# A change to a kernel

A Trainium2 kernel in Tile for eight cores. Each change is traced through the code before it is run; then its result is given, and at the end why.

## The inputs

From the reference program:

~~~python
D_MODEL = 1024
BATCH = 1
SEQ = 1024
DEPTH = 1
D_FF = 2816
POOL_WIDTH = D_MODEL // 2
POOL_WINDOWS = (2, 4, 8, 16)
N_POOL_GROUPS = len(POOL_WINDOWS)
POOL_GROUP = POOL_WIDTH // N_POOL_GROUPS
N_SB_HEADS = 8
SB_HEAD_DIM = 64
SB_WIDTH = N_SB_HEADS * SB_HEAD_DIM
Q_BLOCK = 128
IN_WIDTH = POOL_WIDTH + 3 * SB_WIDTH + 2 * D_MODEL
RMS_EPS = 1e-6
kernel_name = "macaron_pool_stickbreaking_gated_hybrid"
_drawn_inputs = setup_float32
def setup_float32(seed: int = 0) -> dict:
    key = jax.random.key(0)
    ks = jax.random.split(key, 20)
    f32 = jnp.float32
    def w(k, shape, fan_in):
        return jax.random.normal(k, shape, f32) * (fan_in ** -0.5)
    def gain(k, shape):
        return 1.0 + 0.05 * jax.random.normal(k, shape, f32)
    L = DEPTH
    return {
        "x": jax.random.normal(ks[0], (BATCH, SEQ, D_MODEL), f32),
        "ffn1_norm": gain(ks[1], (L, D_MODEL)),
        "ffn1_w_gate_up": w(ks[2], (L, D_MODEL, 2 * D_FF), D_MODEL),
        "ffn1_w_down": w(ks[3], (L, D_FF, D_MODEL), D_FF),
        "mix_norm": gain(ks[4], (L, D_MODEL)),
        "w_in": w(ks[5], (L, D_MODEL, IN_WIDTH), D_MODEL),
        "pool_w_group": w(ks[6], (L, N_POOL_GROUPS, POOL_GROUP, POOL_GROUP), POOL_GROUP),
        "pool_scale": gain(ks[7], (L, POOL_WIDTH)),
        "w_branch_pool": w(ks[8], (L, POOL_WIDTH, D_MODEL), POOL_WIDTH),
        "w_branch_attn": w(ks[9], (L, SB_WIDTH, D_MODEL), SB_WIDTH),
        "w_out": w(ks[10], (L, D_MODEL, D_MODEL), D_MODEL),
        "ffn2_norm": gain(ks[11], (L, D_MODEL)),
        "ffn2_w_gate_up": w(ks[12], (L, D_MODEL, 2 * D_FF), D_MODEL),
        "ffn2_w_down": w(ks[13], (L, D_FF, D_MODEL), D_FF),
        "final_norm": gain(ks[14], (D_MODEL,)),
    }
def setup_float32(seed=0):
    import zlib
    import numpy as np
    out = dict(_drawn_inputs(seed))
    spreads = {}
    factors = {'pool_scale': 2.817, 'ffn2_norm': 3.247}
    for name, (base, spread) in spreads.items():
        noise = np.random.default_rng([zlib.crc32(name.encode()), seed]).standard_normal(out[name].shape)
        drawn = base * np.exp(spread * noise) if base else spread * noise
        out[name] = __import__('jax').numpy.asarray(drawn.astype(out[name].dtype))
    for name, factor in factors.items():
        out[name] = (out[name] * factor).astype(out[name].dtype)
    return out
def setup_inputs():
    return {k: jnp.asarray(v).astype(jnp.bfloat16) for k, v in setup_float32(0).items()}
~~~

## The kernel

This version passes the check below.

~~~python
import contextlib
import ml_dtypes
import numpy as np
import concourse.bass as bass
from concourse import mybir
from concourse.libnrt import PhysicalAddress, get_dma_mask_from_physical, logical_to_physical_core_id
BF = mybir.dt.bfloat16
F32 = mybir.dt.float32
ACT = mybir.ActivationFunctionType
ALU = mybir.AluOpType
P = 128
EPS = 1e-6
FF = 1408
CH = [(0, 512), (512, 512), (1024, 384)]
WINDOWS = (2, 4, 8, 16)
def input_shard_spec():
    return {
        "x": (None, ("core_a", "core_b"), None),
        "ffn1_w_down": (None, "hbm", None),
        "ffn2_w_down": (None, "hbm", None),
    }
def _consts():
    i = np.arange(P)
    ident = np.eye(P, dtype=np.float32)
    negt = -(i[:, None] >= i[None, :]).astype(np.float32)
    negone = -np.ones((P, P), np.float32)
    strict = (i[:, None] < i[None, :])
    mask01 = strict.astype(np.float32)
    maskadd = np.where(strict, 0.0, -1e30).astype(np.float32)
    sq = np.concatenate([ident, negt, negone, mask01, maskadd], axis=1)
    band = np.zeros((8, P, 4, P), np.float32)
    halo = np.zeros((8, 16, 4, P), np.float32)
    for r in range(8):
        for g, w in enumerate(WINDOWS):
            for s in range(P):
                pos = r * P + s
                cnt = min(pos + 1, w)
                for d in range(w):
                    if pos - d < 0:
                        break
                    if s - d >= 0:
                        band[r, s - d, g, s] += 1.0 / cnt
                    else:
                        halo[r, 16 + s - d, g, s] += 1.0 / cnt
                band[r, s, g, s] -= 1.0
    bf = ml_dtypes.bfloat16
    return sq.astype(bf), band.reshape(8, P, 512).astype(bf), halo.reshape(8, 16, 512).astype(bf)
def _peer(arm, rank):
    me = arm.logical % 8
    node = arm.node_id_4
    src = logical_to_physical_core_id(arm.logical, node)
    dst = logical_to_physical_core_id(arm.logical - me + rank, node)
    pa = PhysicalAddress.from_phys(dst)
    return pa, get_dma_mask_from_physical(src, dst)
def _fan(arm, per=2):
    me = arm.logical % 8
    taken, out = 0, {}
    order = sorted(range(8), key=lambda r: bin(_peer(arm, r)[1]).count("1"))
    for r in order:
        pa, mask = _peer(arm, r)
        free = mask & ~taken
        es = [e for e in range(16) if free >> e & 1][:per]
        assert len(es) == per
        m = sum(1 << e for e in es)
        taken |= m
        out[r] = (pa, m)
    return out
def kernel(tc, ins, outs):
    nc = tc.nc
    E = mybir.EngineType
    sq_np, band_np, halo_np = _consts()
    sq_d = nc.inline_tensor(sq_np, name="csq")
    band_d = nc.inline_tensor(band_np, name="cband")
    halo_d = nc.inline_tensor(halo_np, name="chalo")
    out = outs[0]
    ORDERED = {E.PE, E.SP, E.Pool}
    es = contextlib.ExitStack()
    with es:
        cp = es.enter_context(tc.sbuf_pool(name="cp", bufs=1))
        wp = es.enter_context(tc.sbuf_pool(name="wp", bufs=12))
        rp = es.enter_context(tc.sbuf_pool(name="rp", bufs=8))
        sb = es.enter_context(tc.sbuf_pool(name="sb", bufs=2))
        ps = es.enter_context(tc.psum_pool(name="ps", bufs=2))
        def mm_tile(name):
            return ps.tile([P, 512], F32, name=name, tag="mm", bufs=4)
        def tr_tile(name):
            return ps.tile([P, 8, P], BF, name=name, tag="tr", bufs=2)
        def acc_tile(name):
            return ps.tile([P, 512], F32, name=name, tag="acc", bufs=2)
        rx1 = cp.tile([P, 1024], BF, name="rx1")
        qkr = cp.tile([P, 8, 256], BF, name="qkr")
        vr = cp.tile([P, 8, P], BF, name="vr")
        hal = cp.tile([P, 512], BF, name="hal")
        otr = cp.tile([P, 4, P], BF, name="otr")
        u2 = cp.tile([P, 2, 8, P], BF, name="u2")
        r2p = cp.tile([P, 1], F32, name="r2p")
        rx2 = cp.tile([P, 1024], BF, name="rx2")
        every = cp.tile([P, 7, 1024], BF, name="every")
        csq = cp.tile([P, 5, P], BF, name="csq_s")
        ident, negt, negone, mask01, maskadd = (csq[:, k, :] for k in range(5))
        sq_v = sq_d[:, :].rearrange("p (a b) -> p a b", a=5)
        xs = [rp.tile([P, 1024], BF, name=f"xs{t}", tag="t2") for t in range(2)]
        nc.scalar.dma_start(out=csq[:, 0:1, :], in_=sq_v[:, 0:1, :])
        nc.sync.dma_start(out=xs[0][:], in_=ins["x"][0, 0:P, :])
        nc.scalar.dma_start(out=xs[1][:], in_=ins["x"][0, P:2 * P, :])
        grow = cp.tile([28, P], BF, name="grow")
        nc.scalar.dma_start(out=grow[0:8, :], in_=ins["ffn1_norm"][0].rearrange("(a p) -> a p", p=P))
        pid = nc.sync.partition_id()
        j = pid % 2
        neghalf = cp.tile([P, 2], F32, name="neghalf")
        nc.gpsimd.memset(neghalf[:], -0.5)
        warm = cp.tile([P, 1], F32, name="warm")
        nc.scalar.activation(warm[:], neghalf[:, 0:1], ACT.Silu)
        nc.vector.memset(qkr[64:P, :, :], 0.0)
        nc.vector.memset(vr[:, :, 64:P], 0.0)
        nc.vector.memset(hal[:], 0.0)
        S_RX1, S_QK, S_V, S_HAL, S_OT, S_U2, S_R2, S_RX2, S_OUT = range(9)
        cc = es.enter_context(tc.collective(
            replica_groups=[list(range(8))],
            shared_outs=[t[:] for t in (rx1, qkr, vr, hal, otr, u2, r2p, rx2, every)],
            sems=S_OUT + 7,
        ))
        es.enter_context(tc.manual_schedule(engines=ORDERED))
        jt = nc.tensor.partition_id() % 2
        def after(dma, *sources):
            for s in sources:
                tc.add_manual_dep(dma.ins, s.ins.name, mybir.DependencyInfo(
                    mybir.DependencyClass.Sync, mybir.DependencyReason.DATA), reason="load behind an exchange")
        def load_gu(n, c, which, pieces=1):
            o, w = CH[c]
            t = wp.tile([P, 8, w], BF, name=f"w{which}{c}_{n}", tag="w")
            col = j * FF + (2 * FF if which == "u" else 0) + o
            src = ins[f"ffn{n}_w_gate_up"][0, :, bass.ds(col, w)].rearrange("(k p) n -> p k n", p=P)
            s = 8 // pieces
            d = [nc.sync.dma_start(out=t[:, a * s:a * s + s, :], in_=src[:, a * s:a * s + s, :]) for a in range(pieces)]
            return t, d[0]
        def load_rows(name, ap, a, b):
            t = wp.tile([P, b - a, 1024], BF, name=name, tag="w")
            d = nc.sync.dma_start(out=t[:], in_=ap.rearrange("(k p) n -> p k n", p=P)[:, a:b, :])
            return t, d
        def load_in(nm, o):
            t = wp.tile([P, 8, 512], BF, name=f"win_{nm}", tag="w")
            d = nc.sync.dma_start(out=t[:], in_=ins["w_in"][0].rearrange("(k p) n -> p k n", p=P)[:, :, o:o + 512])
            return t, d
        DN = ((0, 4), (4, 8), (8, 11))
        wgu, wd = {1: [], 2: []}, {1: [], 2: []}
        wgu[1].append((load_gu(1, 0, "g", 4)[0], load_gu(1, 0, "u", 4)[0]))
        wgu[1].append((load_gu(1, 1, "g", 2)[0], load_gu(1, 1, "u", 2)[0]))
        for a, nm in ((1, "mix_norm"), (2, "ffn2_norm")):
            nc.sync.dma_start(out=grow[8 * a:8 * a + 8, :], in_=ins[nm][0].rearrange("(a p) -> a p", p=P))
        nc.sync.dma_start(out=grow[24:28, :], in_=ins["pool_scale"][0].rearrange("(a p) -> a p", p=P))
        nc.sync.dma_start(out=csq[:, 1:5, :], in_=sq_v[:, 1:5, :])
        xo = cp.tile([P, 1024], BF, name="xo")
        nc.sync.dma_start(out=xo[:], in_=ins["x"][0, bass.ds(j * P, P), :])
        band = cp.tile([P, 4, P], BF, name="band")
        nc.sync.dma_start(out=band[:], in_=band_d[bass.ds(pid, 1), :, :].rearrange("o p (g s) -> (o p) g s", g=4))
        halo = cp.tile([P, 4, P], BF, name="halo")
        nc.vector.memset(halo[:], 0.0)
        nc.sync.dma_start(out=halo[0:16, :, :], in_=halo_d[bass.ds(pid, 1), :, :].rearrange("o p (g s) -> (o p) g s", g=4))
        wgr = cp.tile([P, 4, P], BF, name="wgr")
        nc.sync.dma_start(out=wgr[:], in_=ins["pool_w_group"][0].rearrange("g c d -> c g d"))
        wgu[1].append((load_gu(1, 2, "g")[0], load_gu(1, 2, "u")[0]))
        for a, b in DN:
            wd[1].append(load_rows(f"wd{a}_1", ins["ffn1_w_down"][0], a, b)[0])
        win = {}
        win["k"] = load_in("k", 1024)[0]
        win["q"] = load_in("q", 512)[0]
        mark = cp.tile([P, 8], F32, name="mark")
        marks = []
        def send(fn, engines=(E.Pool,)):
            for arm in tc.SwitchCoreId(list(engines), n=256):
                fn(arm)
            if E.SP not in engines:
                n = len(marks)
                marks.append(nc.gpsimd.memset(mark[:, n:n + 1], 0.0))
                return marks[-1]
        def to_pair(arm, dst, src, sem, one=False):
            pa, mask = _peer(arm, (arm.logical % 8) ^ 1)
            cc.remote_dma(dst, src, remote_sem=cc.sems[sem], pid=pa.pnc, routing_id=pa.rid, dma_engine_mask=1 if one else mask)
        gT = cp.tile([P, 28], F32, name="gT")
        id32 = cp.tile([P, P], F32, name="id32")
        nc.vector.tensor_copy(id32[:], ident)
        class Rms:
            def __init__(self, name):
                self.ss = sb.tile([P, 4], F32, name="ss")
                self.name, self.n, self.ms = name, 0, None
            def add(self, hb, lo, hi):
                junk = sb.tile([P, 512], BF, name="junk", bufs=1)
                nc.scalar.activation(junk[:, 0:hi - lo], hb[:, lo:hi], ACT.Square, scale=1.0 / 32.0, accum_out=self.ss[:, self.n:self.n + 1])
                ms = sb.tile([P, 1], F32, name="ms", bufs=4)
                if self.ms is None:
                    nc.vector.tensor_scalar(ms[:], self.ss[:, 0:1], EPS, None, op0=ALU.add)
                else:
                    nc.vector.tensor_tensor(ms[:], self.ms[:], self.ss[:, self.n:self.n + 1], op=ALU.add)
                self.n += 1
                self.ms = ms
            def done(self):
                r = cp.tile([P, 1], F32, name=self.name)
                nc.gpsimd.tensor_tensor(r[:], self.ms[:], neghalf[:, 0:1], op=ALU.pow)
                return r
        def spread(r, out):
            a = acc_tile("rb")
            nc.tensor.matmul(a[:, 0:P], lhsT=r[:, 0:1].to_broadcast([P, P]), rhs=id32[:], start=True, stop=True)
            nc.scalar.copy(out, a[:, 0:P])
        class Flip:
            def __init__(self, hb, g0, uT):
                self.hb, self.g0, self.uT = hb, g0, uT
                self.tp = {}
            def pe(self, *groups):
                for ks in groups:
                    tp = tr_tile("tp")
                    for i, k in enumerate(ks):
                        nc.tensor.transpose(tp[:, i, :], self.hb[:, k * P:(k + 1) * P], ident)
                        self.tp[k] = (tp, i)
            def act(self, ks):
                for k in ks:
                    tp, i = self.tp[k]
                    nc.scalar.activation(self.uT[:, k, :], tp[:, i, :], ACT.Copy, scale=gT[:, self.g0 + k:self.g0 + k + 1])
            def dve(self, ks):
                tp, i = self.tp[ks[0]]
                a, n = ks[0], len(ks)
                g = gT[:, self.g0 + a:self.g0 + a + n].unsqueeze(2).to_broadcast([P, n, P])
                nc.vector.tensor_tensor(self.uT[:, a:a + n, :], tp[:, i:i + n, :], g, op=ALU.mult)
        class Ffn:
            def __init__(self, n, uT, rb):
                self.n, self.uT, self.rb = n, uT, rb
                self.hT = sb.tile([P, 11, 2, P], BF, name="hT", tag="wide", bufs=1)
            def bank(self):
                return mm_tile("gu")
            def mm(self, bank, which, c, b, ks, ts=slice(0, 2), joint=False):
                w = wgu[self.n][c][which]
                out = bank[:].rearrange("p (w t n) -> p w t n", w=2, t=2)[:, which, ts, :]
                for k in ks:
                    nc.tensor.matmul(out, lhsT=w[:, k, b * P:(b + 1) * P], rhs=self.uT[:, ts, k, :],
                                     start=k == 0 and not (joint and which), stop=k == 7 and not (joint and not which), skip_group_check=joint)
            def finish(self, bank, c, b, ts=slice(0, 2)):
                n = ts.stop - ts.start
                t = sb.tile([P, 2, 2, P], F32, name="gut")
                v = bank[:].rearrange("p (w t n) -> p w t n", w=2, t=2)
                for w in range(2) if n == 2 else (slice(0, 2),):
                    if n == 2:
                        nc.vector.tensor_tensor(t[:, w, :, :], v[:, w, :, :], self.rb[:], op=ALU.mult)
                    else:
                        i = ts.start
                        nc.vector.tensor_tensor(t[:, :, i, :], v[:, :, i, :], self.rb[:, i, :].unsqueeze(1).to_broadcast([P, 2, P]), op=ALU.mult)
                s = sb.tile([P, 2, P], BF, name="silu")
                nc.scalar.activation(s[:, ts, :], t[:, 0, ts, :], ACT.Silu)
                nc.vector.tensor_tensor(self.hT[:, CH[c][0] // P + b, ts, :], s[:, ts, :], t[:, 1, ts, :], op=ALU.mult)
            def chunk(self, c):
                for b in range(CH[c][1] // P):
                    k = self.bank()
                    self.mm(k, 0, c, b, range(8))
                    self.mm(k, 1, c, b, range(8))
                    self.finish(k, c, b)
            def down(self, slot, acc, lo, hi, ks):
                for k in ks:
                    if isinstance(slot, int):
                        w = self.hT[:, k, slot, :]
                    else:
                        w = self.hT[:, k, bass.ds(slot, 1), :].rearrange("p o n -> p (o n)")
                    nc.tensor.matmul(acc, lhsT=w, rhs=wd[self.n][k // 4][:, k % 4, lo:hi], start=k == 0, stop=k == 10)
            def partial(self, slot, rx, sem, resid):
                acc = [acc_tile("dacc") for _ in range(2)]
                tx = rp.tile([P, 1024], BF, name=f"tx{self.n}", tag="t2")
                self.down(slot, acc[0][:], 0, 512, range(11))
                nc.scalar.copy(tx[:, 0:512], acc[0][:])
                self.down(slot, acc[1][:], 512, 1024, range(11))
                nc.vector.tensor_copy(tx[:, 512:1024], acc[1][:])
                sent = send(lambda arm: to_pair(arm, rx[:], tx[:], sem))
                cc.wait_inc(cc.sems[sem], 16, acquire=[rx[:]])
                t = sb.tile([P, 1024], F32, name="resid", tag="mid", bufs=1)
                for n in range(2):
                    s = slice(n * 512, n * 512 + 512)
                    nc.vector.scalar_tensor_tensor(t[:, s], rx[:, s], 0.5, resid[:, s], op0=ALU.mult, op1=ALU.add)
                return t, sent
        def half_add(h, acc, t, lo, hi):
            nc.vector.scalar_tensor_tensor(h[:, lo:hi], acc, 0.5, t[:, lo:hi], op0=ALU.mult, op1=ALU.add)
        xT = sb.tile([P, 2, 8, P], BF, name="xT", tag="mid", bufs=1)
        fx = [Flip(xs[t], 0, xT[:, t]) for t in range(2)]
        gps = acc_tile("gps")
        nc.tensor.matmul(gps[:, 0:8], lhsT=grow[0:8, :], rhs=ident[0:8, 0:8], start=True, stop=True)
        nc.vector.tensor_copy(gT[:, 0:8], gps[:, 0:8])
        F1 = Ffn(1, xT, None)
        b0 = [F1.bank() for _ in range(4)]
        fx[0].pe(range(0, 4), range(4, 8))
        fx[0].dve((0, 1))
        fx[0].dve((2, 3))
        fx[0].act(range(4, 8))
        fx[1].pe(range(0, 4), range(4, 8))
        fx[1].dve((0, 1))
        fx[1].dve((2, 3))
        fx[1].act(range(4, 8))
        for k in range(8):
            for b in range(4):
                F1.mm(b0[b], 0, 0, b, (k,))
        rb1 = cp.tile([P, 2, P], F32, name="rb1")
        rq = [Rms("r1a"), Rms("r1b")]
        for t in range(2):
            rq[t].add(xs[t], 0, 512)
            rq[t].add(xs[t], 512, 1024)
            spread(rq[t].done(), rb1[:, t, :])
        F1.rb = rb1
        for b in range(4):
            F1.mm(b0[b], 1, 0, b, range(8))
            F1.finish(b0[b], 0, b)
        F1.chunk(1)
        gps = acc_tile("gps")
        nc.tensor.matmul(gps[:, 0:28], lhsT=grow[:], rhs=ident[0:28, 0:28], start=True, stop=True)
        nc.vector.tensor_copy(gT[:, 8:28], gps[:, 8:28])
        F1.chunk(2)
        t1, sent = F1.partial(1 - jt, rx1, S_RX1, xo)
        win["x"], d = load_in("x", 0)
        after(d, sent)
        win["v"] = load_in("v", 1536)[0]
        win["g0"] = load_in("g0", 2048)[0]
        h1 = cp.tile([P, 1024], BF, name="h1")
        ao = [acc_tile("dacc") for _ in range(2)]
        F1.down(jt, ao[0][:], 0, 512, range(11))
        half_add(h1, ao[0][:], t1, 0, 512)
        uT = rp.tile([P, 8, P], BF, name="uT", tag="t2")
        f1 = Flip(h1, 8, uT)
        rm = Rms("rmix")
        F1.down(jt, ao[1][:], 512, 1024, range(8))
        f1.pe((0, 1), (2, 3))
        f1.dve((0, 1))
        f1.act((2, 3))
        rm.add(h1, 0, 512)
        F1.down(jt, ao[1][:], 512, 1024, range(8, 11))
        def turned(bank, nm, b, ks):
            for k in ks:
                nc.tensor.matmul(bank[:, b * P:(b + 1) * P], lhsT=win[nm][:, k, b * P:(b + 1) * P], rhs=uT[:, k, :],
                                 start=k == 0 and b == 0, stop=k == 7 and b == 3, skip_group_check=True)
        def turned4(bank, nm, ks):
            for b in range(4):
                turned(bank, nm, b, ks)
        def quad(bank):
            return bank[:].rearrange("p (b n) -> p b n", b=4)
        kp, qp = mm_tile("p_k"), mm_tile("p_q")
        turned4(kp, "k", range(4))
        half_add(h1, ao[1][:, 0:256], t1, 512, 768)
        half_add(h1, ao[1][:, 256:512], t1, 768, 1024)
        f1.pe((4, 5), (6, 7))
        f1.dve((4, 5))
        f1.act((6, 7))
        rm.add(h1, 512, 1024)
        r1 = rm.done()
        turned4(qp, "q", range(4))
        turned4(kp, "k", range(4, 8))
        R1 = cp.tile([P, P], F32, name="R1")
        spread(r1, R1[:])
        R1b = R1[:].unsqueeze(1).to_broadcast([P, 4, P])
        qks = rp.tile([P, 4, 2, P], BF, name="qks", tag="t2")
        nc.vector.tensor_tensor(qks[:, :, 1, :], quad(kp), R1b, op=ALU.mult)
        turned4(qp, "q", range(4, 8))
        nc.vector.scalar_tensor_tensor(qks[:, :, 0, :], quad(qp), 0.125, R1b, op0=ALU.mult, op1=ALU.mult)
        def fan_out(arm, src, dst, sem):
            tr = []
            for h, (pa, m) in _fan(arm).items():
                tr.append(bass.RemoteDMATransfer(
                    dma_engine_mask=m, srcs=[src(h)],
                    dsts=[bass.Dst(dst, rid=pa.rid, pnc=pa.pnc, write_sem=cc.sems[sem].sem)], alu_op=0))
            cc.remote_dma_fused(tr)
        qk_sent = send(lambda arm: fan_out(
            arm, lambda h: qks[(h % 2) * 64:(h % 2) * 64 + 64, h // 2, :, :], qkr[0:64, arm.logical % 8, :], S_QK))
        win["g1"], d = load_in("g1", 2560)
        after(d, qk_sent)
        def rows(nm):
            a = mm_tile(f"p_{nm}")
            for k in range(8):
                nc.tensor.matmul(a[:], lhsT=uT[:, k, :], rhs=win[nm][:, k, :], start=k == 0, stop=k == 7)
            return a
        xpp = rows("x")
        xrow = cp.tile([P, 512], BF, name="xrow")
        nc.vector.tensor_scalar(xrow[:], xpp[:], r1[:, 0:1], None, op0=ALU.mult)
        vp = rows("v")
        vrow = cp.tile([P, 512], BF, name="vrow")
        nc.scalar.activation(vrow[:], vp[:], ACT.Copy, scale=r1[:, 0:1])
        def halo_v(arm):
            pa, mask = _peer(arm, (arm.logical + 1) % 8)
            m = sum(1 << e for e in [e for e in range(16) if mask >> e & 1][:4])
            cc.remote_dma(hal[0:16, :], xrow[112:128, :], remote_sem=cc.sems[S_HAL], pid=pa.pnc, routing_id=pa.rid, dma_engine_mask=m)
            fan_out(arm, lambda h: vrow[:, h * 64:(h + 1) * 64], vr[:, arm.logical % 8, 0:64], S_V)
        v_sent = send(halo_v)
        cc.wait_inc(cc.sems[S_QK], 16, acquire=[qkr[:]])
        cc.wait_inc(cc.sems[S_HAL], 4, acquire=[hal[:]])
        cc.wait_inc(cc.sems[S_V], 16, acquire=[vr[:]])
        wbp, d = load_rows("wbp", ins["w_branch_pool"][0], 0, 4)
        after(d, v_sent)
        win["g2"] = load_in("g2", 3072)[0]
        win["g3"] = load_in("g3", 3584)[0]
        wba, _ = load_rows("wba", ins["w_branch_attn"][0], 0, 4)
        wo = [load_rows("wo0", ins["w_out"][0], 0, 4)[0]]
        th = cp.tile([P, 16, P], BF, name="th")
        def gate(gi):
            a = mm_tile("gl")
            turned4(a, f"g{gi}", range(8))
            t = sb.tile([P, 4, P], F32, name="glr")
            nc.vector.tensor_tensor(t[:], quad(a), R1b, op=ALU.mult)
            nc.scalar.activation(th[:, 4 * gi:4 * gi + 4, :], t[:], ACT.Tanh, scale=0.5)
        gate(0)
        gate(1)
        sp_all = sb.tile([P, 36, P], BF, name="sp", tag="wide", bufs=1)
        ssum_all = sb.tile([P, 28, P], BF, name="ssum", tag="mid", bufs=1)
        sp, ssum = [], []
        for jj in range(8):
            o = jj * (17 - jj) // 2
            sp.append(sp_all[:, o:o + 8 - jj, :])
            o -= jj
            ssum.append(ssum_all[:, o:o + 7 - jj, :])
        def first_pass(jj):
            for lo, hi in ((4, 8), (0, 4)):
                a0 = max(lo, jj)
                if a0 >= hi:
                    continue
                n = hi - a0
                z = mm_tile("z")
                nc.tensor.matmul(z[:, :n * P], lhsT=qkr[:, jj, P:2 * P], rhs=qkr[:, a0:hi, 0:P], start=True, stop=True)
                nc.scalar.activation(sp[jj][:, a0 - jj:hi - jj, :], z[:, :n * P].rearrange("p (a b) -> p a b", b=P), ACT.Softplus)
            nc.vector.tensor_tensor(sp[jj][:, 0, :], sp[jj][:, 0, :], mask01, op=ALU.mult)
            if jj > 0:
                if jj < 7:
                    nc.vector.tensor_tensor(ssum[jj - 1][:, 1:, :], sp[jj][:, 1:, :], ssum[jj][:], op=ALU.add)
                nc.vector.tensor_copy(ssum[jj - 1][:, 0, :], sp[jj][:, 0, :])
        mpT = rp.tile([P, 8, P], BF, name="mpT", tag="t2")
        def branch(a, w, src, n):
            for b in range(4):
                c = (4 * n + b) * P
                for k in range(4):
                    nc.tensor.matmul(a[:, b * P:(b + 1) * P], lhsT=w[:, k, c:c + P], rhs=src[:, k, :], start=k == 0, stop=k == 3)
        def pool_out(n):
            a = acc_tile("yb")
            branch(a, wbp, y2T, n)
            s = slice(4 * n, 4 * n + 4)
            nc.vector.scalar_tensor_tensor(mpT[:, s, :], th[:, s, :], 1.0, quad(a), op0=ALU.add, op1=ALU.mult)
        first_pass(7)
        first_pass(6)
        first_pass(5)
        yp = acc_tile("yp")
        for g in range(4):
            cs = slice(g * P, (g + 1) * P)
            nc.tensor.matmul(yp[:, cs], lhsT=xrow[:, cs], rhs=band[:, g, :], start=True, stop=False)
            nc.tensor.matmul(yp[:, cs], lhsT=hal[:, cs], rhs=halo[:, g, :], start=False, stop=True)
        ypT = cp.tile([P, 512], BF, name="ypT")
        nc.vector.tensor_copy(ypT[:], yp[:])
        first_pass(4)
        y2 = acc_tile("y2")
        for g in range(4):
            cs = slice(g * P, (g + 1) * P)
            nc.tensor.matmul(y2[:, cs], lhsT=wgr[:, g, :], rhs=ypT[:, cs], start=True, stop=True)
        y2T = cp.tile([P, 4, P], BF, name="y2T")
        nc.vector.tensor_tensor(y2T[:], quad(y2), gT[:, 24:28].unsqueeze(2).to_broadcast([P, 4, P]), op=ALU.mult)
        first_pass(3)
        pool_out(0)
        for jj in (2, 1, 0):
            first_pass(jj)
        oS = rp.tile([64, 1024], BF, name="oS", tag="t2")
        oacc = {4: acc_tile("oacc"), 0: acc_tile("oacc")}
        units = [(4, jj) for jj in (4, 5, 6, 7, 3, 2, 1, 0)] + [(0, jj) for jj in (0, 1, 2, 3)]
        late = []
        def values(lo, jj, at, n):
            hi = lo + 4
            first, last = (4, 0) if lo else (0, 3)
            nc.tensor.matmul(oacc[lo][:, (4 - n) * P:512], lhsT=vr[:, jj, :], rhs=at[:, :n * P], start=jj == first, stop=jj == last, skip_group_check=True)
            if jj == last:
                nc.vector.tensor_copy(oS[:, lo * P:hi * P], oacc[lo][0:64, :])
        for lo, jj in units:
            hi = lo + 4
            a0 = max(lo, jj)
            n = hi - a0
            L = mm_tile("L")
            nc.tensor.matmul(L[:, :n * P], lhsT=qkr[:, jj, P:2 * P], rhs=qkr[:, a0:hi, 0:P], start=True, stop=False)
            if a0 == jj:
                nc.tensor.matmul(L[:, 0:P], lhsT=ident, rhs=maskadd, start=False, stop=False)
            s0 = max(a0, jj + 1)
            if s0 < hi:
                nc.tensor.matmul(L[:, (s0 - a0) * P:n * P], lhsT=negone, rhs=ssum[jj][:, s0 - jj - 1:hi - jj - 1, :], start=False, stop=False)
            nc.tensor.matmul(L[:, :n * P], lhsT=negt, rhs=sp[jj][:, a0 - jj:hi - jj, :], start=False, stop=True)
            at = sb.tile([P, 512], BF, name="at", bufs=4)
            nc.scalar.activation(at[:, :n * P], L[:, :n * P], ACT.Exp)
            late.append((lo, jj, at, n))
            if (lo, jj) == (4, 6):
                pool_out(1)
            if len(late) > 2:
                values(*late.pop(0))
        while late:
            values(*late.pop(0))
        back_sent = send(lambda arm: fan_out(
            arm, lambda h: oS[:, h * P:(h + 1) * P], otr[(arm.logical % 2) * 64:(arm.logical % 2) * 64 + 64, arm.logical % 8 // 2, :], S_OT))
        cc.wait_inc(cc.sems[S_OT], 16, acquire=[otr[:]])
        t, d = load_rows("wo1", ins["w_out"][0], 4, 8)
        after(d, back_sent)
        wo.append(t)
        wgu[2].append((load_gu(2, 0, "g")[0], load_gu(2, 0, "u")[0]))
        gfin = cp.tile([P, 1024], BF, name="gfin")
        gate(2)
        mT = rp.tile([P, 8, P], BF, name="mT", tag="t2")
        oa = [acc_tile("oa") for _ in range(2)]
        def merge(n):
            a = mm_tile("ya")
            branch(a, wba, otr, n)
            s = slice(4 * n, 4 * n + 4)
            ms_ = sb.tile([P, 4, P], BF, name="ms_")
            nc.vector.scalar_tensor_tensor(ms_[:], th[:, 8 + 4 * n:12 + 4 * n, :], 1.0, quad(a), op0=ALU.add, op1=ALU.mult)
            nc.vector.tensor_tensor(mT[:, s, :], mpT[:, s, :], ms_[:], op=ALU.add)
        def out_part(n, ks):
            for k in ks:
                nc.tensor.matmul(oa[n][:], lhsT=mT[:, k, :], rhs=wo[k // 4][:, k % 4, n * 512:(n + 1) * 512], start=k == 0, stop=k == 7)
        merge(0)
        gate(3)
        merge(1)
        out_part(0, range(4))
        out_part(1, range(4))
        h2 = cp.tile([P, 1024], BF, name="h2")
        f2 = Flip(h2, 16, u2[:, 1])
        r2m = Rms("r2o")
        def half2(lo, hi):
            half_add(h2, oa[lo // 512][:, lo % 512:(hi - 1) % 512 + 1], h1, lo, hi)
        out_part(0, range(4, 8))
        half2(0, 512)
        out_part(1, range(4, 7))
        f2.pe((0, 1), (2, 3))
        f2.dve((0, 1))
        f2.act((2, 3))
        out_part(1, range(7, 8))
        r2m.add(h2, 0, 512)
        half2(512, 768)
        half2(768, 1024)
        rb2 = cp.tile([P, 2, P], F32, name="rb2")
        F2 = Ffn(2, u2, rb2)
        own, peer = slice(1, 2), slice(0, 1)
        b0 = [F2.bank() for _ in range(4)]
        for b in range(4):
            F2.mm(b0[b], 0, 0, b, range(4), own, joint=True)
        f2.pe((4, 5), (6, 7))
        f2.dve((4, 5))
        f2.act((6, 7))
        r2m.add(h2, 512, 1024)
        r2 = r2m.done()
        for b in range(4):
            F2.mm(b0[b], 1, 0, b, range(4), own, joint=True)
        for b in range(4):
            F2.mm(b0[b], 0, 0, b, range(4, 8), own, joint=True)
        spread(r2, rb2[:, 1, :])
        for b in range(4):
            F2.mm(b0[b], 1, 0, b, range(4, 8), own, joint=True)
        def u2_send(arm):
            to_pair(arm, u2[:, 0], u2[:, 1], S_U2)
            to_pair(arm, r2p[:], r2[:], S_R2, one=True)
        u2_sent = send(u2_send)
        cc.wait_inc(cc.sems[S_U2], 16, acquire=[u2[:, 0]])
        cc.wait_inc(cc.sems[S_R2], 1, acquire=[r2p[:]])
        t, d = load_gu(2, 1, "g")
        after(d, u2_sent)
        wgu[2].append((t, load_gu(2, 1, "u")[0]))
        wgu[2].append((load_gu(2, 2, "g")[0], load_gu(2, 2, "u")[0]))
        for a, b in DN:
            wd[2].append(load_rows(f"wd{a}_2", ins["ffn2_w_down"][0], a, b)[0])
        nc.sync.dma_start(out=gfin[:], in_=ins["final_norm"].rearrange("(o n) -> o n", o=1).to_broadcast([P, 1024]))
        for b in range(4):
            F2.finish(b0[b], 0, b, own)
            F2.mm(b0[b], 0, 0, b, range(8), peer)
            F2.mm(b0[b], 1, 0, b, range(8), peer)
            if b == 0:
                spread(r2p, rb2[:, 0, :])
        for b in range(4):
            F2.finish(b0[b], 0, b, peer)
        F2.chunk(1)
        F2.chunk(2)
        t2, _ = F2.partial(0, rx2, S_RX2, h2)
        h3 = sb.tile([P, 1024], F32, name="h3", bufs=1)
        hg = cp.tile([P, 1024], BF, name="hg")
        ao = [acc_tile("dacc"), acc_tile("dacc"), mm_tile("dacc3")]
        rf = Rms("r3")
        ranges = ((0, 512), (512, 832), (832, 1024))
        for i, (lo, hi) in enumerate(ranges):
            a = ao[i][:, 0:hi - lo]
            F2.down(1, a, lo, hi, range(11))
            half_add(h3, a, t2, lo, hi)
            if i < 2:
                rf.add(h3, lo, hi)
        lo, hi = ranges[2]
        ms = sb.tile([P, 1], F32, name="msf")
        junk2 = sb.tile([P, 192], F32, name="junk2", bufs=1)
        nc.vector.tensor_tensor_reduce(out=junk2[:], in0=h3[:, lo:hi], in1=h3[:, lo:hi], scale=1.0 / 1024.0, scalar=rf.ms[:, 0:1],
                                       op0=ALU.mult, op1=ALU.add, accum_out=ms[:])
        rf.ms = ms
        r3 = rf.done()
        for lo, hi in ranges:
            nc.vector.tensor_tensor(hg[:, lo:hi], h3[:, lo:hi], gfin[:, lo:hi], op=ALU.mult)
        fin = rp.tile([P, 1024], BF, name="fin", tag="t2")
        nc.vector.tensor_scalar(fin[:], hg[:], r3[:, 0:1], None, op0=ALU.mult)
        def gather(arm):
            me = arm.logical % 8
            if me:
                pa, mask = _peer(arm, 0)
                cc.remote_dma(every[:, me - 1, :], fin[:], remote_sem=cc.sems[S_OUT + me - 1], pid=pa.pnc, routing_id=pa.rid, dma_engine_mask=mask)
                return
            rows = out[0].rearrange("(r p) n -> r p n", p=P)
            nc.sync.dma_start(out=rows[0], in_=fin[:])
            for r in range(1, 8):
                n = bin(get_dma_mask_from_physical(
                    logical_to_physical_core_id(arm.logical + r, arm.node_id_4),
                    logical_to_physical_core_id(arm.logical, arm.node_id_4))).count("1")
                cc.wait_inc(cc.sems[S_OUT + r - 1], n, acquire=[every[:, r - 1, :]])
                nc.sync.dma_start(out=rows[r], in_=every[:, r - 1, :])
        send(gather, engines=(E.Pool, E.SP))
~~~

## The check

Each version is built for the chip and then run in the instruction-level simulator with its race detector on. The run must end, and the outputs must be finite and agree with the reference within bounds. A version can fail by a data race, a semaphore race, a deadlock, NaN or inf, wrong values, a read of memory that it has not written, or a refusal by the build. The simulator fills memory that was never written with NaN and refuses most reads of bytes that still belong to an earlier tile. Tile gives a tile its slot at its first write; tiles of one tag take their slots in the order in which the code first writes them, while other ready work may be reordered; a deadlock over slots is found when the kernel is built.

## Change 1, to the kernel above

~~~diff
--- before.py
+++ after.py
@@ -73,7 +73,7 @@
     band_d = nc.inline_tensor(band_np, name="cband")
     halo_d = nc.inline_tensor(halo_np, name="chalo")
     out = outs[0]
-    ORDERED = {E.PE, E.SP, E.Pool}
+    ORDERED = {E.PE, E.SP, E.Pool, E.Activation}
     es = contextlib.ExitStack()
     with es:
         cp = es.enter_context(tc.sbuf_pool(name="cp", bufs=1))
@@ -96,6 +96,7 @@
         r2p = cp.tile([P, 1], F32, name="r2p")
         rx2 = cp.tile([P, 1024], BF, name="rx2")
         every = cp.tile([P, 7, 1024], BF, name="every")
+        jt = nc.tensor.partition_id() % 2
         csq = cp.tile([P, 5, P], BF, name="csq_s")
         ident, negt, negone, mask01, maskadd = (csq[:, k, :] for k in range(5))
         sq_v = sq_d[:, :].rearrange("p (a b) -> p a b", a=5)
@@ -111,17 +112,19 @@
         nc.gpsimd.memset(neghalf[:], -0.5)
         warm = cp.tile([P, 1], F32, name="warm")
         nc.scalar.activation(warm[:], neghalf[:, 0:1], ACT.Silu)
+        nc.vector.memset(hal[:], 0.0)
         nc.vector.memset(qkr[64:P, :, :], 0.0)
         nc.vector.memset(vr[:, :, 64:P], 0.0)
-        nc.vector.memset(hal[:], 0.0)
+        halo = cp.tile([P, 4, P], BF, name="halo")
+        nc.vector.memset(halo[:], 0.0)
         S_RX1, S_QK, S_V, S_HAL, S_OT, S_U2, S_R2, S_RX2, S_OUT = range(9)
         cc = es.enter_context(tc.collective(
             replica_groups=[list(range(8))],
             shared_outs=[t[:] for t in (rx1, qkr, vr, hal, otr, u2, r2p, rx2, every)],
             sems=S_OUT + 7,
         ))
-        es.enter_context(tc.manual_schedule(engines=ORDERED))
-        jt = nc.tensor.partition_id() % 2
+        order = contextlib.ExitStack()
+        order.enter_context(tc.manual_schedule(engines=ORDERED))
         def after(dma, *sources):
             for s in sources:
                 tc.add_manual_dep(dma.ins, s.ins.name, mybir.DependencyInfo(
@@ -146,6 +149,10 @@
         wgu, wd = {1: [], 2: []}, {1: [], 2: []}
         wgu[1].append((load_gu(1, 0, "g", 4)[0], load_gu(1, 0, "u", 4)[0]))
         wgu[1].append((load_gu(1, 1, "g", 2)[0], load_gu(1, 1, "u", 2)[0]))
+        wgu[1].append((load_gu(1, 2, "g")[0], load_gu(1, 2, "u")[0]))
+        for a, b in DN:
+            wd[1].append(load_rows(f"wd{a}_1", ins["ffn1_w_down"][0], a, b)[0])
+        win = {}
         for a, nm in ((1, "mix_norm"), (2, "ffn2_norm")):
             nc.sync.dma_start(out=grow[8 * a:8 * a + 8, :], in_=ins[nm][0].rearrange("(a p) -> a p", p=P))
         nc.sync.dma_start(out=grow[24:28, :], in_=ins["pool_scale"][0].rearrange("(a p) -> a p", p=P))
@@ -154,17 +161,10 @@
         nc.sync.dma_start(out=xo[:], in_=ins["x"][0, bass.ds(j * P, P), :])
         band = cp.tile([P, 4, P], BF, name="band")
         nc.sync.dma_start(out=band[:], in_=band_d[bass.ds(pid, 1), :, :].rearrange("o p (g s) -> (o p) g s", g=4))
-        halo = cp.tile([P, 4, P], BF, name="halo")
-        nc.vector.memset(halo[:], 0.0)
         nc.sync.dma_start(out=halo[0:16, :, :], in_=halo_d[bass.ds(pid, 1), :, :].rearrange("o p (g s) -> (o p) g s", g=4))
         wgr = cp.tile([P, 4, P], BF, name="wgr")
         nc.sync.dma_start(out=wgr[:], in_=ins["pool_w_group"][0].rearrange("g c d -> c g d"))
-        wgu[1].append((load_gu(1, 2, "g")[0], load_gu(1, 2, "u")[0]))
-        for a, b in DN:
-            wd[1].append(load_rows(f"wd{a}_1", ins["ffn1_w_down"][0], a, b)[0])
-        win = {}
         win["k"] = load_in("k", 1024)[0]
-        win["q"] = load_in("q", 512)[0]
         mark = cp.tile([P, 8], F32, name="mark")
         marks = []
         def send(fn, engines=(E.Pool,)):
@@ -187,14 +187,19 @@
             def add(self, hb, lo, hi):
                 junk = sb.tile([P, 512], BF, name="junk", bufs=1)
                 nc.scalar.activation(junk[:, 0:hi - lo], hb[:, lo:hi], ACT.Square, scale=1.0 / 32.0, accum_out=self.ss[:, self.n:self.n + 1])
-                ms = sb.tile([P, 1], F32, name="ms", bufs=4)
+                self.n += 1
+            def sum(self):
+                for i in range(self.n):
+                    ms = sb.tile([P, 1], F32, name="ms", bufs=4)
+                    if i == 0:
+                        nc.vector.tensor_scalar(ms[:], self.ss[:, 0:1], EPS, None, op0=ALU.add)
+                    else:
+                        nc.vector.tensor_tensor(ms[:], self.ms[:], self.ss[:, i:i + 1], op=ALU.add)
+                    self.ms = ms
+                return self.ms
+            def done(self):
                 if self.ms is None:
-                    nc.vector.tensor_scalar(ms[:], self.ss[:, 0:1], EPS, None, op0=ALU.add)
-                else:
-                    nc.vector.tensor_tensor(ms[:], self.ms[:], self.ss[:, self.n:self.n + 1], op=ALU.add)
-                self.n += 1
-                self.ms = ms
-            def done(self):
+                    self.sum()
                 r = cp.tile([P, 1], F32, name=self.name)
                 nc.gpsimd.tensor_tensor(r[:], self.ms[:], neghalf[:, 0:1], op=ALU.pow)
                 return r
@@ -246,6 +251,17 @@
                 s = sb.tile([P, 2, P], BF, name="silu")
                 nc.scalar.activation(s[:, ts, :], t[:, 0, ts, :], ACT.Silu)
                 nc.vector.tensor_tensor(self.hT[:, CH[c][0] // P + b, ts, :], s[:, ts, :], t[:, 1, ts, :], op=ALU.mult)
+            def gates(self, c):
+                n = CH[c][1] // P
+                banks = [self.bank() for _ in range(n)]
+                for k in range(8):
+                    for b in range(n):
+                        self.mm(banks[b], 0, c, b, (k,))
+                return banks
+            def ups(self, c, banks):
+                for b, bank in enumerate(banks):
+                    self.mm(bank, 1, c, b, range(8))
+                    self.finish(bank, c, b)
             def chunk(self, c):
                 for b in range(CH[c][1] // P):
                     k = self.bank()
@@ -277,22 +293,25 @@
             nc.vector.scalar_tensor_tensor(h[:, lo:hi], acc, 0.5, t[:, lo:hi], op0=ALU.mult, op1=ALU.add)
         xT = sb.tile([P, 2, 8, P], BF, name="xT", tag="mid", bufs=1)
         fx = [Flip(xs[t], 0, xT[:, t]) for t in range(2)]
+        busy = mm_tile("busy")
+        def warm_up(n):
+            for _ in range(n):
+                nc.tensor.matmul(busy[:], lhsT=hal[:, 0:P], rhs=hal[:], start=True, stop=True)
+        warm_up(5)
         gps = acc_tile("gps")
         nc.tensor.matmul(gps[:, 0:8], lhsT=grow[0:8, :], rhs=ident[0:8, 0:8], start=True, stop=True)
         nc.vector.tensor_copy(gT[:, 0:8], gps[:, 0:8])
         F1 = Ffn(1, xT, None)
-        b0 = [F1.bank() for _ in range(4)]
         fx[0].pe(range(0, 4), range(4, 8))
         fx[0].dve((0, 1))
         fx[0].dve((2, 3))
         fx[0].act(range(4, 8))
+        warm_up(2)
         fx[1].pe(range(0, 4), range(4, 8))
         fx[1].dve((0, 1))
         fx[1].dve((2, 3))
         fx[1].act(range(4, 8))
-        for k in range(8):
-            for b in range(4):
-                F1.mm(b0[b], 0, 0, b, (k,))
+        b0 = F1.gates(0)
         rb1 = cp.tile([P, 2, P], F32, name="rb1")
         rq = [Rms("r1a"), Rms("r1b")]
         for t in range(2):
@@ -300,17 +319,17 @@
             rq[t].add(xs[t], 512, 1024)
             spread(rq[t].done(), rb1[:, t, :])
         F1.rb = rb1
-        for b in range(4):
-            F1.mm(b0[b], 1, 0, b, range(8))
-            F1.finish(b0[b], 0, b)
-        F1.chunk(1)
+        F1.ups(0, b0)
+        F1.ups(1, F1.gates(1))
+        b2 = F1.gates(2)
         gps = acc_tile("gps")
         nc.tensor.matmul(gps[:, 0:28], lhsT=grow[:], rhs=ident[0:28, 0:28], start=True, stop=True)
         nc.vector.tensor_copy(gT[:, 8:28], gps[:, 8:28])
-        F1.chunk(2)
+        F1.ups(2, b2)
         t1, sent = F1.partial(1 - jt, rx1, S_RX1, xo)
-        win["x"], d = load_in("x", 0)
+        win["q"], d = load_in("q", 512)
         after(d, sent)
+        win["x"] = load_in("x", 0)[0]
         win["v"] = load_in("v", 1536)[0]
         win["g0"] = load_in("g0", 2048)[0]
         h1 = cp.tile([P, 1024], BF, name="h1")
@@ -389,16 +408,17 @@
         win["g2"] = load_in("g2", 3072)[0]
         win["g3"] = load_in("g3", 3584)[0]
         wba, _ = load_rows("wba", ins["w_branch_attn"][0], 0, 4)
-        wo = [load_rows("wo0", ins["w_out"][0], 0, 4)[0]]
+        wo = [load_rows(f"wo{a}", ins["w_out"][0], 4 * a, 4 * a + 4)[0] for a in range(2)]
         th = cp.tile([P, 16, P], BF, name="th")
-        def gate(gi):
+        glr = {}
+        def logits(gi):
             a = mm_tile("gl")
             turned4(a, f"g{gi}", range(8))
-            t = sb.tile([P, 4, P], F32, name="glr")
-            nc.vector.tensor_tensor(t[:], quad(a), R1b, op=ALU.mult)
-            nc.scalar.activation(th[:, 4 * gi:4 * gi + 4, :], t[:], ACT.Tanh, scale=0.5)
-        gate(0)
-        gate(1)
+            glr[gi] = sb.tile([P, 4, P], F32, name="glr", bufs=3)
+            nc.vector.tensor_tensor(glr[gi][:], quad(a), R1b, op=ALU.mult)
+        def gate(gi):
+            nc.scalar.activation(th[:, 4 * gi:4 * gi + 4, :], glr[gi][:], ACT.Tanh, scale=0.5)
+        logits(0)
         sp_all = sb.tile([P, 36, P], BF, name="sp", tag="wide", bufs=1)
         ssum_all = sb.tile([P, 28, P], BF, name="ssum", tag="mid", bufs=1)
         sp, ssum = [], []
@@ -427,11 +447,13 @@
                 c = (4 * n + b) * P
                 for k in range(4):
                     nc.tensor.matmul(a[:, b * P:(b + 1) * P], lhsT=w[:, k, c:c + P], rhs=src[:, k, :], start=k == 0, stop=k == 3)
+        yb = {}
         def pool_out(n):
-            a = acc_tile("yb")
-            branch(a, wbp, y2T, n)
+            yb[n] = acc_tile("yb")
+            branch(yb[n], wbp, y2T, n)
+        def pool_gated(n):
             s = slice(4 * n, 4 * n + 4)
-            nc.vector.scalar_tensor_tensor(mpT[:, s, :], th[:, s, :], 1.0, quad(a), op0=ALU.add, op1=ALU.mult)
+            nc.vector.scalar_tensor_tensor(mpT[:, s, :], th[:, s, :], 1.0, quad(yb[n]), op0=ALU.add, op1=ALU.mult)
         first_pass(7)
         first_pass(6)
         first_pass(5)
@@ -443,16 +465,17 @@
         ypT = cp.tile([P, 512], BF, name="ypT")
         nc.vector.tensor_copy(ypT[:], yp[:])
         first_pass(4)
+        first_pass(3)
+        logits(1)
+        first_pass(2)
         y2 = acc_tile("y2")
         for g in range(4):
             cs = slice(g * P, (g + 1) * P)
             nc.tensor.matmul(y2[:, cs], lhsT=wgr[:, g, :], rhs=ypT[:, cs], start=True, stop=True)
         y2T = cp.tile([P, 4, P], BF, name="y2T")
         nc.vector.tensor_tensor(y2T[:], quad(y2), gT[:, 24:28].unsqueeze(2).to_broadcast([P, 4, P]), op=ALU.mult)
-        first_pass(3)
-        pool_out(0)
-        for jj in (2, 1, 0):
-            first_pass(jj)
+        first_pass(1)
+        first_pass(0)
         oS = rp.tile([64, 1024], BF, name="oS", tag="t2")
         oacc = {4: acc_tile("oacc"), 0: acc_tile("oacc")}
         units = [(4, jj) for jj in (4, 5, 6, 7, 3, 2, 1, 0)] + [(0, jj) for jj in (0, 1, 2, 3)]
@@ -478,8 +501,6 @@
             at = sb.tile([P, 512], BF, name="at", bufs=4)
             nc.scalar.activation(at[:, :n * P], L[:, :n * P], ACT.Exp)
             late.append((lo, jj, at, n))
-            if (lo, jj) == (4, 6):
-                pool_out(1)
             if len(late) > 2:
                 values(*late.pop(0))
         while late:
@@ -487,14 +508,18 @@
         back_sent = send(lambda arm: fan_out(
             arm, lambda h: oS[:, h * P:(h + 1) * P], otr[(arm.logical % 2) * 64:(arm.logical % 2) * 64 + 64, arm.logical % 8 // 2, :], S_OT))
         cc.wait_inc(cc.sems[S_OT], 16, acquire=[otr[:]])
-        t, d = load_rows("wo1", ins["w_out"][0], 4, 8)
+        t, d = load_gu(2, 0, "g")
         after(d, back_sent)
-        wo.append(t)
-        wgu[2].append((load_gu(2, 0, "g")[0], load_gu(2, 0, "u")[0]))
+        wgu[2].append((t, load_gu(2, 0, "u")[0]))
+        wgu[2].append((load_gu(2, 1, "g")[0], load_gu(2, 1, "u")[0]))
         gfin = cp.tile([P, 1024], BF, name="gfin")
+        gate(0)
+        gate(1)
+        logits(2)
+        pool_out(0)
+        pool_gated(0)
         gate(2)
         mT = rp.tile([P, 8, P], BF, name="mT", tag="t2")
-        oa = [acc_tile("oa") for _ in range(2)]
         def merge(n):
             a = mm_tile("ya")
             branch(a, wba, otr, n)
@@ -506,8 +531,12 @@
             for k in ks:
                 nc.tensor.matmul(oa[n][:], lhsT=mT[:, k, :], rhs=wo[k // 4][:, k % 4, n * 512:(n + 1) * 512], start=k == 0, stop=k == 7)
         merge(0)
+        logits(3)
+        pool_out(1)
+        pool_gated(1)
         gate(3)
         merge(1)
+        oa = [acc_tile("oa") for _ in range(2)]
         out_part(0, range(4))
         out_part(1, range(4))
         h2 = cp.tile([P, 1024], BF, name="h2")
@@ -516,12 +545,15 @@
         def half2(lo, hi):
             half_add(h2, oa[lo // 512][:, lo % 512:(hi - 1) % 512 + 1], h1, lo, hi)
         out_part(0, range(4, 8))
-        half2(0, 512)
-        out_part(1, range(4, 7))
-        f2.pe((0, 1), (2, 3))
-        f2.dve((0, 1))
-        f2.act((2, 3))
-        out_part(1, range(7, 8))
+        half2(0, 256)
+        half2(256, 512)
+        out_part(1, range(4, 6))
+        f2.pe((0, 1))
+        f2.act((0, 1))
+        out_part(1, (6,))
+        f2.pe((2, 3))
+        f2.dve((2, 3))
+        out_part(1, (7,))
         r2m.add(h2, 0, 512)
         half2(512, 768)
         half2(768, 1024)
@@ -549,10 +581,9 @@
         u2_sent = send(u2_send)
         cc.wait_inc(cc.sems[S_U2], 16, acquire=[u2[:, 0]])
         cc.wait_inc(cc.sems[S_R2], 1, acquire=[r2p[:]])
-        t, d = load_gu(2, 1, "g")
+        t, d = load_gu(2, 2, "g")
         after(d, u2_sent)
-        wgu[2].append((t, load_gu(2, 1, "u")[0]))
-        wgu[2].append((load_gu(2, 2, "g")[0], load_gu(2, 2, "u")[0]))
+        wgu[2].append((t, load_gu(2, 2, "u")[0]))
         for a, b in DN:
             wd[2].append(load_rows(f"wd{a}_2", ins["ffn2_w_down"][0], a, b)[0])
         nc.sync.dma_start(out=gfin[:], in_=ins["final_norm"].rearrange("(o n) -> o n", o=1).to_broadcast([P, 1024]))
@@ -567,17 +598,24 @@
         F2.chunk(1)
         F2.chunk(2)
         t2, _ = F2.partial(0, rx2, S_RX2, h2)
+        order.close()
+        order.enter_context(tc.manual_schedule(engines=ORDERED | {E.DVE}))
         h3 = sb.tile([P, 1024], F32, name="h3", bufs=1)
         hg = cp.tile([P, 1024], BF, name="hg")
         ao = [acc_tile("dacc"), acc_tile("dacc"), mm_tile("dacc3")]
         rf = Rms("r3")
         ranges = ((0, 512), (512, 832), (832, 1024))
+        def with_gain(lo, hi):
+            nc.vector.tensor_tensor(hg[:, lo:hi], h3[:, lo:hi], gfin[:, lo:hi], op=ALU.mult)
         for i, (lo, hi) in enumerate(ranges):
             a = ao[i][:, 0:hi - lo]
             F2.down(1, a, lo, hi, range(11))
+            if i == 2:
+                rf.sum()
             half_add(h3, a, t2, lo, hi)
             if i < 2:
                 rf.add(h3, lo, hi)
+                with_gain(lo, hi)
         lo, hi = ranges[2]
         ms = sb.tile([P, 1], F32, name="msf")
         junk2 = sb.tile([P, 192], F32, name="junk2", bufs=1)
@@ -585,8 +623,7 @@
                                        op0=ALU.mult, op1=ALU.add, accum_out=ms[:])
         rf.ms = ms
         r3 = rf.done()
-        for lo, hi in ranges:
-            nc.vector.tensor_tensor(hg[:, lo:hi], h3[:, lo:hi], gfin[:, lo:hi], op=ALU.mult)
+        with_gain(lo, hi)
         fin = rp.tile([P, 1024], BF, name="fin", tag="t2")
         nc.vector.tensor_scalar(fin[:], hg[:], r3[:, 0:1], None, op0=ALU.mult)
         def gather(arm):
@@ -604,3 +641,4 @@
                 cc.wait_inc(cc.sems[S_OUT + r - 1], n, acquire=[every[:, r - 1, :]])
                 nc.sync.dma_start(out=rows[r], in_=every[:, r - 1, :])
         send(gather, engines=(E.Pool, E.SP))
+        order.close()
~~~

### Trace

1. Hunks in order.
- `ORDERED` gains `E.Activation`; `jt` moves above the collective.
- The `hal` memset goes first and the `halo` memset moves up; `order` replaces the `es` entry for the manual schedule.
- SP loads: chunk 2 and `wd` of FFN 1 move earlier, `q` moves behind `sent`.
- `Rms`: sums move into `sum()`, run from `done()`.
- `gates`/`ups` split the FFN 1 chunks (tag `mm`, 4 banks).
- `busy` and `warm_up`: new PE matmuls reading `hal`, tag `mm`.
- `wo1` loads earlier; `gate` splits into `logits` and `gate`, with `glr` at 3 buffers.
- `pool_out` splits into itself and `pool_gated`; both run after attention. `oa` moves down.
- `half2`, `f2` and `out_part` have finer pieces. FFN 2 loads shift.
- The tail is also ordered on DVE, with `with_gain`.

2. ACT in code order: can it wait on later code? In the first FFN the order is `act` of both flips, `rq[0]` adds, the `spread` copy, `rq[1]` adds, its copy, then the Silus. Each `spread` copy needs `done()`, whose DVE sum and Pool `pow` precede it in code, and a PE matmul behind `gates(0)`. `gates(0)` needs the flips, its weight load and, for one bank, the `busy` slot, all earlier in code. Later, `gate(0)` follows the Exps and needs `logits(0)`, long before. No ACT instruction needs a later one.

3. Tag `w`, 12 slots. First writes: 1-6 FFN 1 gate/up, 7-9 `wd`, 10 k, 11 q, 12 x, 13 v, 14 g0, 15 g1, 16 `wbp`, 17 g2, 18 g3, 19 `wba`, 20-21 `wo`, 22-25 FFN 2 chunks 0 and 1, 26-27 chunk 2, 28-30 `wd`. Load 13 needs load 1, last read in `ups(0)`. Load 21 needs load 9, finished with `F1.down(jt, ...)`. Loads 24 and 25 need x and v, read by `rows`. Load 28 needs g2, last read in `logits(2)`; load 30 needs `wbp`, last read in `pool_out(1)`. Each release precedes `u2_sent` or `back_sent` in code, so the SP queue has no cycle.

4. Tag `mm`, 4 slots. `busy` is first; `gates(0)` takes three free slots and then the `busy` slot, after `warm_up(2)`, which stands earlier on PE. `gates(1)` needs all four banks of `b0`, released by `finish` in `ups(0)`. `gates(2)` takes three released by `ups(1)`. At k=0 each gate group starts in its own bank; the up group starts in the other half after the gate's k=7. The Trainium skill's PSUM page says that `first_mm` clears bits and not data, so the completed gate half survives.

5. Tag `acc`, 2 slots. The sequence is `yp`, `y2`, `oacc[4]`, `oacc[0]`, `yb0`, `yb1`, `oa0`, `oa1`. `yp` is freed by `ypT`, `y2` by `y2T`, the `oacc` pair by the copies at `jj == last`, `yb0` by `pool_gated(0)`, `yb1` by `pool_gated(1)`. `oa0` is first written in `out_part(0, range(4))`, after both. The slots turn over.

6. Moved values. `mpT[:, 0:4]` is written before `merge(0)` and 4:8 before `merge(1)`; `th` 0-7 by `gate(0)` and `gate(1)` before either `pool_gated`, 8-11 by `gate(2)`, 12-15 by `gate(3)`. `glr` 3 takes the slot of `glr` 0, whose read, `gate(0)`, is earlier. `half2(256, 512)` slices 256:512. `f2.dve((2, 3))` reads places 0:2 of its own `tp` tile. These reads find their bytes.

7. `Rms`. Two `add` calls leave `n` = 2; `sum()` makes EPS + ss0, then + ss1, as before. For `r3`, `rf.sum()` at i=2 sets `ms`, the reduce reads `rf.ms`, then `rf.ms = ms`, so `done()` skips `sum()`. In the DVE-ordered tail, `half_add`, `with_gain` and the reduce follow their producers, and `gfin` was loaded earlier. Same sums.

8. Space, because `glr` adds 2048 bytes. wp 12×8192 = 98304; rp 8×2048 = 16384. cp: shared tiles 30720; csq, grow, xo, band, halo, wgr 6656; rb1, rb2, R1, id32 3072; h1, h2, gfin, hg 8192; xrow, vrow, ypT, y2T 4096; th 4096; small ones about 416: 57248. sb: wide 9216, mid 7168, gut 4096, silu 1024, glr 6144, at 4096, ms_ 2048, h3 4096, junk 1024, junk2 768, small ones 256: 39936. Total 211872 of about 212,800 (about 208 KiB): about 950 bytes spare.

9. The warm-up reads `hal`. Are the bytes written? `nc.vector.memset(hal[:], 0.0)` covers [128, 512], so no NaN. Operands are BF SBUF and the output is one fp32 bank: legal.

10. But `hal` is in `shared_outs`, and core r writes core r+1's `hal[0:16, :]` through `halo_v`. Formerly the only local access before `cc.wait_inc(cc.sems[S_HAL], 4, acquire=[hal[:]])` was the memset, ahead of `tc.collective`. The seven warm-up matmuls now stand after that entry. What holds the remote write behind them?

11. For r = 0: core 1's warm-up precedes, on PE, the matmuls that feed its `tx`; core 0 waits on S_RX1 before `h1`, `uT`, `xrow` and its `halo_v`. That chain orders the pair. For r = 1, the receiver is core 2. Core 1's `xrow` depends on its own work and on rx1 from core 0, since `to_pair` uses `^ 1`. Its waits on S_QK, S_HAL and S_V stand after `send(halo_v)`. Among the transfers traced here, no increment from core 2 precedes core 1's write. The same holds for 3→4, 5→6 and 7→0.

12. Could the local acquire close it? It orders core 2's later reads after arrival, not core 1's write after core 2's early reads. The collective's readiness signalling is not printed, but its entry stands before the warm-up, so nothing visible places these reads ahead of it. The read of `hal[0:16, :]` and the remote write are unordered; large timing distance is not order.

13. Weighing: slots, values, space and tail close. The one open place is the warm-up reading `hal` after the collective opens, against a neighbouring pair's remote write. Data values would scarcely suffer, as `busy` is never read, so the race detector should be what stops it. The remaining doubt is the unseen readiness handshake, which could cover those reads. The forecast is a data race on `hal`.

Verdict before the run: it fails with a data race (chance of passing: 42 in 100).

### Result

The version failed with a data race.

~~~text
concourse.bass_interp.WorkerRaceCondition: Worker process crashed during simulation: 3 (exit code 1), 7 (exit code 1)
Worker 3 raised bass_rust.RaceCondition: Multi-core race on hal_112: prior op issued by core 2, current op issued by core 1 (detected on core 2)
WRITE(hal_112) without proper synchronization with prior op READ(hal_112) which is core 2 PE instruction #31, but this WRITE is only synchronized with core 2 PE instructions through #0.
Prior Instruction I-4692 :  PE Ldweights in=[dt.bfloat16@hal_112_set:[[512, 128], [1, 128]]] tile_size=(128, 128) tile_position=(0, 0)  layer=timed_kernel
Current Instruction I-1238 :  PL RemoteDMAHostgenTriggerAnt wait:S[monotonic_255]>=R[Pool_monotonic_255_cnt] out=[dt.bfloat16@hal_112_set:[[512, 16], [1, 512]]] in=[dt.bfloat16@xrow_1214_set+57344:[[512, 16], [1, 512]]] local_sem_update=SyncUpdate(sync_type='semaphore', id=131, ant_name='DMAHOSTGEN3_88', update_mode='sem-add-imm', update_value=4, update_reg=None) dma_engine_masks=[15] alu_ops=[0] n_srcs=[1] n_dsts=[1] dst_core_ids=[6] dst_routing_ids=[0] dst_write_sems=[104] dst_write_sem_names=['collective_3_88'] src_core_ids=[256] src_read_sems=[256] src_read_sem_names=['']  layer=timed_kern [cut]
Prior Instruction Traceback:
File "kernel.py", line 309, in kernel
warm_up(2)
File "kernel.py", line 299, in warm_up
nc.tensor.matmul(busy[:], lhsT=hal[:, 0:P], rhs=hal[:], start=True, stop=True)
Current Instruction Traceback:
File "kernel.py", line 402, in kernel
v_sent = send(halo_v)
File "kernel.py", line 172, in send
fn(arm)
File "kernel.py", line 400, in halo_v
cc.remote_dma(hal[0:16, :], xrow[112:128, :], remote_sem
~~~

## Trying a fix

Steps 10 to 13 found this fault: the prior read of `hal_112` is core 2's PE Ldweights from `warm_up(2)`, the current write is core 1's `halo_v`, synchronized only through PE #0. The warm-up needs zeros in a local tile; tag `junk` supplies them without extra space.

~~~diff
--- before.py
+++ after.py
@@ -113,4 +113,6 @@
         warm = cp.tile([P, 1], F32, name="warm")
         nc.scalar.activation(warm[:], neghalf[:, 0:1], ACT.Silu)
+        still = sb.tile([P, 512], BF, name="still", tag="junk", bufs=1)
+        nc.vector.memset(still[:], 0.0)
         nc.vector.memset(hal[:], 0.0)
         nc.vector.memset(qkr[64:P, :, :], 0.0)
@@ -186,5 +188,5 @@
                 self.name, self.n, self.ms = name, 0, None
             def add(self, hb, lo, hi):
-                junk = sb.tile([P, 512], BF, name="junk", bufs=1)
+                junk = sb.tile([P, 512], BF, name="junk", tag="junk", bufs=1)
                 nc.scalar.activation(junk[:, 0:hi - lo], hb[:, lo:hi], ACT.Square, scale=1.0 / 32.0, accum_out=self.ss[:, self.n:self.n + 1])
                 self.n += 1
@@ -297,5 +299,5 @@
         def warm_up(n):
             for _ in range(n):
-                nc.tensor.matmul(busy[:], lhsT=hal[:, 0:P], rhs=hal[:], start=True, stop=True)
+                nc.tensor.matmul(busy[:], lhsT=still[:, 0:P], rhs=still[:], start=True, stop=True)
         warm_up(5)
         gps = acc_tile("gps")
~~~

No peer writes `still`, so the seven warm-up matmuls leave the exchange, and `hal` is again touched locally only by its memset before the collective and by reads after the acquire. The one `junk` slot passes to the first `Rms.add` after `warm_up(2)`, which stands earlier in code and needs nothing from ACT's later work, so no cycle appears. Space stays at 211872 of about 212,800 bytes. The remaining risk is a second fault that the race hid in the reordered tail or loads. Chance of passing: 88 in 100.

The patched version passed the check.

The pass confirms that taking the warm-up off `hal` removes the race and that the check finds no second fault behind it; the patched version was not run on a chip. The patch cures the fault. The `junk` slot adds no wait: the ACT queue's `fx[1].act`, ahead of the first Square, already needs transposes behind `warm_up(2)`. It costs one more memset. A tile of its own in `cp` would take 1024 bytes, more than the about 950 spare.

## Why change 1 failed

The rule comes from the message: a remote write must be ordered after every earlier access by the receiver to those bytes. Before the change, the only local access to `hal` ahead of the acquire was the memset, which stands before the collective's entry.

`busy` is never read. On a chip the overlap could alter only that discarded product, so only the checker objects.

The trace in hindsight. Steps 10 to 12 decided it, and the message settles the doubt of step 12: the unprinted readiness signalling does not cover the warm-up reads. Of the other pairs in step 11 (3→4, 5→6, 7→0) the printed message lists only worker 7, which is core 6, the receiver of 5→6, and does not say what it raised.

Step 3 is false in "load 1, last read in `ups(0)`": load 1 is the gate half of chunk 0, last read in `gates(0)`; `ups(0)` reads load 2. The slot still turns over.

The space sum of step 8 recounts to 211872 bytes. The patched version keeps it, because `still` shares the slot of `junk`.

To carry over. When a change adds reads or writes of a buffer listed in `shared_outs` after the collective is entered, and before the remote write's arrival is acquired, trace whether the remote writer waits, directly or through other cores, for a count that is ordered after those accesses; a receiver's `acquire` orders only its later accesses.
